# A change to a kernel

A Trainium2 kernel in raw Bass. Each change is traced through the code before it is run; then its result is given, and at the end why.

## The inputs

From the reference program:

~~~python
D_MODEL = 1024
BATCH = 1
SEQ = 256
DEPTH = 1
CHUNK = 64
HEAD_DIM = 64
N_HEADS_SB = 4
N_HEADS_CH = 8
CONV_CH = 256
CONV_WIDTH = 3
N_PREV_CHUNKS = 8
BAND = (N_PREV_CHUNKS + 1) * CHUNK
REL_CLIP = 128
Q_BLOCK = 128
D_SB = N_HEADS_SB * HEAD_DIM
D_CH = N_HEADS_CH * HEAD_DIM
D_MIX = D_SB + D_CH + CONV_CH
D_IN = 3 * D_SB + 3 * D_CH + 3 * CONV_CH
N_OUT_GROUPS = D_MIX // HEAD_DIM
D_FF = ((8 * D_MODEL // 3 + 255) // 256) * 256
EPS = 1e-6
GMLP_WIDTH = 768
GMLP_GROUPS = 4
GMLP_GROUP_DIM = GMLP_WIDTH // GMLP_GROUPS
GMLP_CHUNK = 128
HEADS_PER_GROUP = 4
DILATED_GROUPS = ((128, 1), (512, 4), (2048, 16))
N_ATTN_GROUPS = 3
N_ATTN_HEADS = N_ATTN_GROUPS * HEADS_PER_GROUP
ATTN_WIDTH = N_ATTN_HEADS * HEAD_DIM
ATTN_OUT_WIDTH = HEADS_PER_GROUP * HEAD_DIM
ATTN_BLOCK = 128
ROPE_THETA = 500000.0
ROT_DIM = HEAD_DIM // 4
N_BRANCHES = 2
IN_WIDTH = 2 * GMLP_WIDTH + 3 * ATTN_WIDTH + N_BRANCHES * D_MODEL
D_FF_2 = 2816
_drawn_inputs = setup_inputs
def setup_inputs(seed=0):
    out = dict(first_inputs(seed))
    for name, value in second_inputs(seed + 1).items():
        if name != "x":
            out[name + "_2"] = value
    return out
def setup_inputs(seed=0):
    import zlib
    import numpy as np
    out = dict(_drawn_inputs(seed))
    spreads = {}
    factors = {'q_norm_w': 4.219,
     'k_norm_w': 5.337,
     'out_norm_w': 3.388,
     'ffn_norm_w': 4.665,
     'mix_norm_g_2': 7.198,
     'gmlp_norm_g_2': 27.676,
     'ffn_norm_g_2': 16.537,
     'conv_b_2': 47.222,
     'final_norm_g_2': 8.111,
     'b_spatial_2': 3.419}
    for name, (base, spread) in spreads.items():
        noise = np.random.default_rng([zlib.crc32(name.encode()), seed]).standard_normal(out[name].shape)
        drawn = base * np.exp(spread * noise) if base else spread * noise
        out[name] = __import__('jax').numpy.asarray(drawn.astype(out[name].dtype))
    for name, factor in factors.items():
        out[name] = (out[name] * factor).astype(out[name].dtype)
    return out
~~~

## The kernel

This version passes the check below. Parts that the changes do not touch are left out, as marked.

~~~python
import concourse.bass as bass
from concourse import mybir
import numpy as np
F32 = mybir.dt.float32
F32R = mybir.dt.float32r
I32 = mybir.dt.int32
ALU = mybir.AluOpType
ACT = mybir.ActivationFunctionType
AX = mybir.AxisListType
D = 1024
FF = 2816
NF = FF // 128
KT = D // 128
EPS = 1e-6
BIG = 1.0e30
# ... lines 16 to 18 left out
UNIT = 1024
XT = 264
# ... lines 21 to 57 left out
        units.append([(name, k, c0, 128) for k in range(KT)])
# ... lines 59 to 93 left out
class Queue:
    def __init__(self, sem):
        self.sem, self.count, self.ops, self.seen = sem, 0, [], {}
    def wait(self, *tokens):
        for sem, value in tokens:
            if self.seen.get(sem.name, 0) < value:
                self.seen[sem.name] = value
                self.ops.append((None, sem, value))
    def __call__(self, fn, *tokens, inc=True):
        self.wait(*tokens)
        self.ops.append([fn, inc])
        if inc:
            self.count += 1
            return (self.sem, self.count)
    def mark(self):
        if not self.ops[-1][1]:
            self.ops[-1][1] = True
            self.count += 1
        return (self.sem, self.count)
    def dma(self, sem, value, fn, *tokens):
        self.wait(*tokens)
        self.ops.append((fn, sem))
        return (sem, value)
    def play(self, eng):
        for op in self.ops:
            if op[0] is None:
                eng.wait_ge(op[1], op[2])
            elif op[1] is True:
                op[0](eng).then_inc(self.sem, 1)
            elif op[1] is False:
# ... lines 124 to 126 left out
def two_block_program(nc, T, out):
    units = weight_units()
    NU = len(units)
    NR, NH, LA = 4, 7, 5
# ... lines 131 to 151 left out
    pos_i = M("pos_i", [128, 2], I32)
# ... lines 153 to 159 left out
    xa_h, xa_l = xa[:, :, 0, :], xa[:, :, 1, :]
    xb_at = M.lo
    xb = M("xb", [128, KT, 2, 256], F32R)
    xb_h, xb_l = xb[:, :, 0, :], xb[:, :, 1, :]
# ... lines 164 to 172 left out
    pb = [nc.alloc_psum_tensor(f"bank{i}", [128, 512], F32) for i in range(8)]
    def semaphore(name):
        return nc.alloc_semaphore(f"s_{name}")
    sraw = [semaphore(f"raw{i}") for i in range(NR)]
    P, A, V, G = [Queue(semaphore(n)) for n in ("pe", "act", "dve", "pool")]
    S = Queue(None)
    def mm(o, l, r, start, stop, *w, inc=False):
        return P(lambda e: e.matmul(o, l, r, start=start, stop=stop), *w, inc=inc)
    def mm3(o, lh, ll, rh, rl, first, last, *w):
        mm(o, lh, rh, first, False, *w)
        mm(o, lh, rl, False, False)
        mm(o, ll, rh, False, last)
    def tr(o, i):
        P(lambda e: e.transpose(o, i, ident[:, :]), id_tok, inc=False)
    def act(o, i, f, *w, **kw):
        return A(lambda e: e.activation(o, i, f, **kw), *w)
    def copy(o, i, *w, **kw):
        return act(o, i, ACT.Copy, *w, **kw)
    def vcopy(o, i, *w):
        return V(lambda e: e.tensor_copy(o, i), *w)
    def tt(q, o, a, b, op, *w):
        return q(lambda e: e.tensor_tensor(out=o, in0=a, in1=b, op=op), *w)
    def ts(q, o, a, s1, s2, op0, op1, *w):
        if op1 is None:
            return q(lambda e: e.tensor_scalar(o, a, s1, None, op0=op0), *w)
        return q(lambda e: e.tensor_scalar(o, a, s1, s2, op0=op0, op1=op1), *w)
    def stt(o, a, s, b, op0, op1, *w):
        return V(lambda e: e.scalar_tensor_tensor(out=o, in0=a, scalar=s, in1=b, op0=op0, op1=op1), *w)
    def rsum(o, i, *w):
        return V(lambda e: e.tensor_reduce(o, i, AX.X, ALU.add), *w)
    def reciprocal(o, i, *w):
        return V(lambda e: e.reciprocal(o, i), *w)
    def low(o, src, hi, *w):
        return tt(V, o, src, hi.bitcast(F32), ALU.subtract, *w)
    def low_gain(o, src, gain, hi, *w):
        return stt(o, src, gain, hi.bitcast(F32), ALU.mult, ALU.subtract, *w)
    def memset(o, v, *w):
        return G(lambda e: e.memset(o, v), *w)
    def select(o, pattern, op, fill, base, cm, *w):
        return G(lambda e: e.affine_select(out=o, in_=o, compare_op=op, fill=fill, base=base,
                                           pattern=pattern, channel_multiplier=cm), *w)
    def inv_sqrt(o, i, n, *w):
        return tt(G, o, i, half[:, 0:n], ALU.pow, half_tok, *w)
    def flat(ap):
        return ap.rearrange("p a b -> p (a b)")
# ... lines 218 to 224 left out
    def load_to(c):
        while weights["load"] <= min(c, NU // 2 - 1):
# ... lines 227 to 230 left out
            tok = S.dma(sraw[n % NR], 16 * loads[n % NR],
                        lambda e, n=n, slot=slot: e.dma_start(slot[:, :], T["w"][n - 2]), *split_before)
            raw_tok[2 * n], raw_tok[2 * n + 1] = tok, tok
            weights["load"] += 1
    def load_unit(u):
        c, o = u // 2, slice(u % 2 * UNIT, u % 2 * UNIT + UNIT)
        raw_tok[u] = S.dma(semaphore(f"unit{u}"), 16, lambda e: e.dma_start(raw[c][:, o], T["w"][c - 2][:, o]))
        weights["load"] = c + 1
    def split_half(u, i):
        o = slice(i * 512, i * 512 + 512)
        src = first[:, 2 * u + i, XT:XT + 512]
        h, l = whi[u][:, o], wlo[u][:, o]
        whi_tok[u, i] = copy(h, src, first_tok[2 * u + i])
        wlo_tok[u, i] = wlo_tok[u] = low(l, src, h, whi_tok[u, i])
        weights["split"] = u + 1
    def split_to(u):
        while weights["split"] <= min(u, NU - 1) and not weights["hold"]:
# ... lines 248 to 251 left out
            src = raw[c % NR][:, (n % 2) * UNIT:(n % 2 + 1) * UNIT]
            h, l = whi[n % NH][:, :], wlo[n % NH][:, :]
            used_before = [wfree[n - NH]] if n >= NH else []
            whi_tok[n] = copy(h, src, raw_tok[n], *used_before)
            wlo_tok[n] = low(l, src, h, whi_tok[n])
            weights["split"] += 1
            if n % 2 == 1:
                load_to(c + NR)
    def next_units(n):
        weights["unit"] += n
        return list(range(weights["unit"] - n, weights["unit"]))
    pending = []
    def later(fn):
        pending.append(fn)
    def run_pending():
        now = list(pending)
        pending.clear()
        for fn in now:
            fn()
    def unit(u):
        split_to(u + LA)
        run_pending()
        P.wait(wlo_tok[u])
        return whi[u % NH], wlo[u % NH]
    def release(u):
# ... lines 277 to 289 stand in the diff
        for k in range(KT):
            mm(pb[bank][:, :], h[:, k * 128:k * 128 + 128], flat(x[:, k, :, :]), k == 0, False,
               *(bank_free[bank] if k == 0 else []), *ready(k))
        for k in range(KT):
            mm(pb[bank][:, 0:256], l[:, k * 128:k * 128 + 128], x[:, k, 0, :], False, k == KT - 1)
        return release(u)
    def join(o, bank, p, *w):
        a = copy(o, pb[bank][:, 256:512], p, *w)
        v = tt(V, o, pb[bank][:, 0:256], o, ALU.add, a)
        bank_free[bank] = [v]
        return v
    acc_tok = {}
    def out_unit(u, ts_, lh, ll, first, last, *w, halves=(0, 1)):
        h, l = unit(u)
        for t in ts_:
            for hf in halves:
                bank = 4 + 2 * t + hf
                mm3(pb[bank][:, :], lh[:, t * 128:t * 128 + 128], ll[:, t * 128:t * 128 + 128],
                    h[:, hf * 512:hf * 512 + 512], l[:, hf * 512:hf * 512 + 512], first, last,
                    *(bank_free[bank] if first else []), *w)
                if last:
                    acc_tok[t, hf] = P.mark()
    gain_tok, norm_tok = {}, {"x": [], "xn0": [], "xn1": [], "dst": []}
    ld_row = [semaphore(f"row{i}") for i in range(2)]
    rows = [0, 0]
    def load_gain(slot, name, *w):
        rows[slot] += 1
        gain_tok[name] = S.dma(ld_row[slot], 16 * rows[slot], lambda e: e.dma_start(
            gains[slot][:, :], T[name].broadcast_to([128, D])), *w)
    def add_norm(t, slot, name, to):
        sqs = []
        for hf in range(2):
            bank = 4 + 2 * t + hf
            c = slice(hf * 512, hf * 512 + 512)
            v = tt(V, xres[:, t, c], pb[bank][:, :], xres[:, t, c], ALU.add, acc_tok[t, hf], *norm_tok["x"])
            bank_free[bank] = [v]
            sqs.append(act(to[:, c], xres[:, t, c], ACT.Square, v, *norm_tok[f"xn{hf}"], scale=1.0 / 32,
                           accum_out=ss[:, 2 * t + hf:2 * t + hf + 1]))
        norm_tok["x"] = [sqs[1]]
        if t == 1:
            c = slice(0, 512)
            weighted = tt(V, to[:, c], xres[:, t, c], gains[slot][:, c], ALU.mult, sqs[0], gain_tok[name])
            norm_tok["x"].append(weighted)
        g = ts(G, mean[:, t:t + 1], ss[:, 2 * t:2 * t + 1], ss[:, 2 * t + 1:2 * t + 2], EPS, ALU.add, ALU.add, sqs[1])
        g = inv_sqrt(rstd[:, t:t + 1], mean[:, t:t + 1], 1, g)
        if t == 1:
            norm_tok[t, 0] = copy(to[:, c], to[:, c], g, weighted, scale=rstd[:, t:t + 1])
        for hf in range(t, 2):
            c = slice(hf * 512, hf * 512 + 512)
            norm_tok[t, hf] = stt(to[:, c], xres[:, t, c], rstd[:, t:t + 1], gains[slot][:, c], ALU.mult, ALU.mult,
                                  g, gain_tok[name])
    def norm_transposes(t, dh, dl):
        for hf in range(2):
            bank = 2 + hf
            P.wait(norm_tok[t, hf], *bank_free[bank])
            for i in range(4):
                c = hf * 512 + i * 128
                tr(pb[bank][:, i * 128:i * 128 + 128], xn[:, c:c + 128])
            p = P.mark()
            norm_tok[f"xn{hf}"] = [p]
            src = pb[bank][:, :].rearrange("p (k t) -> p k t", k=4)
            oh = dh[:, 4 * hf:4 * hf + 4, t * 128:t * 128 + 128]
            ol = dl[:, 4 * hf:4 * hf + 4, t * 128:t * 128 + 128]
            a = copy(oh, src, p, *norm_tok["dst"])
            v = low(ol, src, oh, a)
            bank_free[bank] = [v]
            norm_tok["T", t, hf] = v
        if t == 1:
            weights["hold"] = False
    def held_out(held, slot, name, dst):
        n = len(held)
        for i, (u, lh, ll, w) in enumerate(held):
            weights["hold"] = i >= n - 2
            out_unit(u, (0,), lh, ll, False, i == n - 1, *w)
        if dst is None:
            return last_out(held, slot, name)
        add_norm(0, slot, name, xn)
        for i, (u, lh, ll, w) in enumerate(held):
            if i == n - 1 and dst is not None:
                norm_transposes(0, *dst)
# ... lines 370 to 375 left out
    def last_out(held, slot, name):
        gain = gains[slot]
        def squares(t, n, c, *w):
            return act(junk[:, c], xres[:, t, c], ACT.Square, *w, scale=1.0 / 32, accum_out=ss[:, n:n + 1])
        v, sqs = [], []
        for hf in range(2):
            c = slice(hf * 512, hf * 512 + 512)
            v.append(tt(V, xres[:, 0, c], pb[4 + hf][:, :], xres[:, 0, c], ALU.add, acc_tok[0, hf], *norm_tok["x"]))
            sqs.append(squares(0, hf, c, v[hf]))
        for hf in range(2):
            c = slice(hf * 512, hf * 512 + 512)
            product = tt(V, xn[:, c], xres[:, 0, c], gain[:, c], ALU.mult, v[hf], gain_tok[name], *norm_tok[f"xn{hf}"])
        g = ts(G, mean[:, 0:1], ss[:, 0:1], ss[:, 1:2], EPS, ALU.add, ALU.add, *sqs)
        g = inv_sqrt(rstd[:, 0:1], mean[:, 0:1], 1, g)
        for hf in range(2):
            c = slice(hf * 512, hf * 512 + 512)
            norm_tok[0, hf] = copy(xn[:, c], xn[:, c], g, product, scale=rstd[:, 0:1])
        sqs, v = [], []
        for n, (bank, c0, c1) in enumerate(((6, 0, 512), (7, 512, 768), (0, 768, 1024))):
            c = slice(c0, c1)
            for i, (u, lh, ll, w) in enumerate(held):
                h, l = unit(u)
                mm3(pb[bank][:, 0:c1 - c0], lh[:, 128:256], ll[:, 128:256], h[:, c], l[:, c], n == 2 and i == 0,
                    i == HOLD - 1, *(bank_free[bank] if n == 2 else []), *w)
            added = slice(c0, D) if n == 1 else c
            v.append(tt(V, xres[:, 1, added], pb[bank][:, 0:added.stop - c0], xres[:, 1, added], ALU.add, P.mark(),
# ... lines 402 to 405 left out
            else:
                most = ts(G, ss[:, 5:6], ss[:, 2:3], ss[:, 3:4], EPS, ALU.add, ALU.add, *sqs)
                total = V(lambda e: e.tensor_tensor_reduce(
                    junk[:, c], xres[:, 1, c], xres[:, 1, c], 1.0 / D, ss[:, 5:6], ALU.mult, ALU.add, mean[:, 1:2]),
# ... lines 410 to 412 left out
        norm_tok[1, 0] = ts(V, last[:, 0:LAST], last[:, 0:LAST], rstd[:, 1:2], None, ALU.mult, None, g, product)
        norm_tok[1, 1] = copy(last[:, LAST:D], last[:, LAST:D], g, product, scale=rstd[:, 1:2])
    ld = {n: semaphore(n) for n in ("vec", "x", "bias", "ws", "bb", "pos")}
    first_tok = [S.dma(semaphore(f"first{k}"), 16, lambda e, k=k: e.dma_start(first[:, k, :], T["first"][k]))
                 for k in range(KT)]
    vec_tok = S.dma(ld["vec"], 16, lambda e: e.dma_start(vec[:, :], T["vec"]))
# ... lines 419 to 424 left out
    id_tok = select(ident[:, :], [[-1, 128]], ALU.not_equal, 1.0, 0, 1, g)
    N = Arena(phase)
# ... lines 427 to 439 left out
    bias = N("bias", [128, 8, 256])
# ... lines 441 to 448 left out
    tri, negs = [at(wk_at + 512 * i, n, [128, 128]) for i, n in enumerate(("tri", "negs"))]
# ... lines 450 to 452 left out
    dgr_h, dgr_l = [at(N.lo + 1024 * i, f"dgr{p}", [128, 256], F32R) for i, p in enumerate("hl")]
# ... lines 454 to 457 left out
    sb_hl, cv_hl = [[at(o + 2048 * j, f"sq{p}{o}", [128, 512], F32R) for j, p in enumerate("hl")] for o in (qa_at, qta_at)]
# ... lines 459 to 463 left out
    den = N("den", [128, 16])
# ... lines 465 to 469 left out
    g = select(tri[:, :], [[-1, 128]], ALU.is_gt, 0.0, 0, 1, g)
    tri_tok = G(lambda e: e.tensor_copy(tri_r[:, :], tri[:, :]), g)
    g = memset(negs[:, :], -1.0)
    neg_tok = G(lambda e: e.tensor_copy(negs_r[:, :], negs[:, :]), g)
    memset(blk[:, :], 0.0)
    memset(blk[0:64, 0:64], 1.0, (G.sem, G.count))
    g = memset(blk[64:128, 64:128], 1.0)
    blk_tok = G(lambda e: e.tensor_copy(blk_r[:, :], blk[:, :]), g)
    eps_tok = memset(eps[:, :], EPS)
    g = memset(sbmask[:, :, :], 0.0)
    select(sbmask[:, 0, :], [[1, 128]], ALU.is_gt, -BIG, 0, -1, g)
    sbm_tok = select(sbmask[:, 2, :], [[1, 128]], ALU.is_gt, -BIG, 0, -1)
    g = tt(G, qkg[:, :], vec[:, V_QK:V_QK + 1], vec[:, V_QK + 1:V_QK + 2], ALU.mult, vec_tok)
    qkg_tok = ts(G, qkg[:, :], qkg[:, :], 0.125, None, ALU.mult, None, g)
    P.wait(one_tok)
    for _ in range(WARM):
        mm(pb[6][:, 0:128], ones[:, :], ones[:, :], True, True)
    A(lambda e: e.preload_act_table_set("natural_log_exp_and_others"), inc=False)
    xtok, xhi_tok = {}, {}
    for k in range(KT):
        x, gn = first[:, k, 0:256], first[:, k, 256:257]
        xhi_tok[k] = copy(xa_h[:, k, :], x, first_tok[k], scale=gn)
        xtok[k] = low_gain(xa_l[:, k, :], x, gn, xa_h[:, k, :], xhi_tok[k])
        split_half(k // 2, k % 2)
    def first_group(w, banks):
        for k in range(KT):
            u, o = k // 2, slice(k % 2 * 512, k % 2 * 512 + 512)
            h, l = whi[u][:, o], wlo[u][:, o]
            parts = ((xa_h, h, (xhi_tok[k], whi_tok[u, k % 2])), (xa_l, h, (xtok[k],)), (xa_h, l, (wlo_tok[u, k % 2],)))
            for i, (x, m, toks) in enumerate(parts):
                for t in range(2):
                    mm(pb[banks[t]][:, :], x[:, k, t * 128:t * 128 + 128], m, k == 0 and i == 0, k == KT - 1 and i == 2, *toks)
# ... lines 502 to 504 left out
    def square_sum(i):
        k = 4 * i
        a = act(xsq[:, k:k + 4, :], first[:, k:k + 4, 0:256], ACT.Square)
        v = tt(V, xsq[:, k:k + 2, :], xsq[:, k:k + 2, :], xsq[:, k + 2:k + 4, :], ALU.add, a)
        return tt(V, xsq[:, k, :], xsq[:, k, :], xsq[:, k + 1, :], ALU.add, v)
# ... lines 510 to 513 left out
    sq_tok.append(tt(V, xsq[:, 0, :], xsq[:, 0, :], xsq[:, 4, :], ALU.add, *sq_tok))
    split_to(LA + 1)
    def rms_1():
        P.wait(sq_tok[2], one_tok)
        for t in range(2):
            mm(pb[7][:, t:t + 1], xsq[:, 0, t * 128:t * 128 + 128], ones[:, 0:1], True, True)
        v = ts(V, mean[:, 0:2], pb[7][:, 0:2], 1.0 / D, EPS, ALU.mult, ALU.add, P.mark())
        bank_free[7] = [v]
        return inv_sqrt(rstd[:, 0:2], mean[:, 0:2], 2, v)
    sb = {}
    def sb_transposes():
        P.wait(*sb["qk"])
        for half_, bank in ((0, 4), (1, 5)):
            for b in range(2):
                for t in range(2):
                    c, i = b * 256 + t * 128, half_ * 256 + b * 128
                    tr(pb[bank][:, c:c + 128], qa[:, t, i:i + 128])
            p = P.mark()
            if half_ == 0:
                sb["qT"] = copy(flat(qta[:, :, :]), pb[bank][:, :], p, scale=0.125)
                bank_free[bank] = [sb["qT"]]
            else:
                sb["kT"] = vcopy(flat(kta[:, :, :]), pb[bank][:, :], p)
                bank_free[bank] = [sb["kT"]]
    def sb_scores(b):
        scored = []
        for i in range(2):
            q, k, bank = qta[64 * i:64 * i + 64, b, :], kta[64 * i:64 * i + 64, b, :], 4 + i
            mm(pb[bank][:, 0:256], k[:, 0:128], q, True, True, sb["qT"], sb["kT"], *bank_free[bank])
            scored.append(mm(pb[bank][:, 256:384], k[:, 128:256], q[:, 128:256], True, True, inc=True))
        for i in range(2):
            zm, sp, _, _ = wk[4 * i:4 * i + 4]
            v = tt(V, zm[:, :], pb[4 + i][:, 0:384], flat(sbmask[:, :, :]), ALU.add, scored[i], sbm_tok,
                   *sb.get(("out", 2 * b + i - 2), []))
            bank_free[4 + i] = [v]
            a = act(sp[:, :], zm[:, :], ACT.Abs, v)
            a = act(sp[:, :], sp[:, :], ACT.Exp, a, scale=-1.0)
            sb["sp", 2 * b + i] = act(sp[:, :], sp[:, :], ACT.Ln, a, bias=1.0)
        for i in range(2):
            zm, sp, L, gm = wk[4 * i:4 * i + 4]
            sb["L", 2 * b + i] = stt(L[:, :], zm[:, :], 0.0, sp[:, :], ALU.max, ALU.add, sb["sp", 2 * b + i])
            sb["g", 2 * b + i] = stt(gm[:, :], zm[:, :], 0.0, sp[:, :], ALU.min, ALU.subtract)
    def sb_parts(b):
        for i in range(2):
            h, L = 2 * b + i, wk[4 * i + 2]
            sb["Lh", h] = copy(L_h[i][:, :], L[:, :], sb["L", h], sb["g", h])
        for i in range(2):
            h, L = 2 * b + i, wk[4 * i + 2]
            sb["Ll", h] = low(L_l[i][:, :], L[:, :], L_h[i][:, :], sb["Lh", h])
    def sb_after(b):
        for i in range(2):
            h, gm, bank = 2 * b + i, wk[4 * i + 3], 4 + i
            o, hi, lo = pb[bank], L_h[i], L_l[i]
            mm(o[:, 0:384], tri_r[:, :], hi[:, :], True, False, sb["Lh", h], tri_tok, neg_tok, *bank_free[bank])
            mm(o[:, 128:256], negs_r[:, :], hi[:, 256:384], False, False)
            mm(o[:, 0:384], tri_r[:, :], lo[:, :], False, False, sb["Ll", h])
            p = mm(o[:, 128:256], negs_r[:, :], lo[:, 256:384], False, True, inc=True)
            v = tt(V, gm[:, :], o[:, 0:384], gm[:, :], ALU.add, p, sb["g", h])
            bank_free[bank] = [v]
            sb["w", h] = act(gm[:, :], gm[:, :], ACT.Exp, v)
    def sb_out(b):
        for k in range(2):
            for i in range(2):
                h, gm = 2 * b + i, wk[4 * i + 3]
                o = pb[7][64 * i:64 * i + 64, 256 * b + 128 * k:256 * b + 256]
                mm(o, va[:, k, h * 64:h * 64 + 64], gm[:, 256 * k:256 + 128 * k], k == 0, k == 1,
                   sb["w", h], *sb["v"], *bank_free[7])
        sb["out", 2 * b] = sb["out", 2 * b + 1] = [P.mark()]
    def feature_norm(y, ybank, kt, ytoks, sbank, f, hl, z, *free):
# ... lines 583 to 587 left out
        def sums():
            P.wait(*parts, blk_tok, *bank_free[sbank])
# ... lines 590 to 603 left out
        def split():
            src, o = z.rearrange("p (k t) -> p k t", k=2), xb_h[:, kt:kt + 2, :]
# ... lines 606 to 610 left out
    def finish(bank, kt, ptok, den_col=None, den_tok=None):
# ... lines 612 to 614 left out
        src, stok = pb[bank][:, :], ptok
        if den_tok is not None:
            stok = tt(V, by64(y[:, :]), by64(src), over64(rden[:, den_col:den_col + 8]), ALU.mult, ptok, den_tok)
            src = y[:, :]
# ... lines 619 to 626 left out
        def transposed():
            P.wait(*v)
# ... lines 629 to 655 left out
    def ch_transposes(src, dst, toks, what):
        P.wait(*toks)
        for hf in range(2):
            bank = 4 + hf
            P.wait(*bank_free[bank])
# ... lines 661 to 671 left out
    def ch_score(h):
        b, p0, bank, s = h // 2, 64 * (h % 2), 4 + h % 2, wk[h % 4]
        used_before = ch["T", h - 4] if h >= 4 else sb["out", 2] + sb["out", 3]
        q, k = qtb[p0:p0 + 64, b, :], ktb[p0:p0 + 64, b, :]
        mm(pb[bank][:, 0:256], q[:, 128:256], k, True, True, ch["qT", b // 2], ch["kT", b // 2], *bank_free[bank])
        p = mm(pb[bank][:, 256:384], q[:, 0:128], k[:, 0:128], True, True, inc=True)
        for c0, c1, m0, t in ((0, 256, 0, 1), (256, 384, 128, 0)):
            i = (h // 4) * 8 + t * 4 + h % 4
            v = V(lambda e, c0=c0, c1=c1, m0=m0, i=i: e.tensor_tensor_reduce(
                s[:, c0:c1], pb[bank][:, c0:c1], bias[:, h, m0:256], -1.0, BIG, ALU.add, ALU.min,
                nmx[:, i:i + 1]), p, bias_tok, *used_before)
            ch["e", h] = act(s[:, c0:c1], s[:, c0:c1], ACT.Exp, v, bias=nmx[:, i:i + 1], scale=-1.0,
                             accum_out=den[:, i:i + 1])
        bank_free[bank] = [v]
    def ch_probs(h):
        bank, s, pt = 6 + h % 2, wk[h % 4], wk[4 + h % 4]
        used_before = ch["out", h - 4] if h >= 4 else sb["out", 2] + sb["out", 3]
        P.wait(ch["e", h], *bank_free[bank])
        for i in range(3):
            tr(pb[bank][:, i * 128:i * 128 + 128], s[:, i * 128:i * 128 + 128])
        p = P.mark()
        ch["T", h] = [p]
        ch["pT", h] = copy(pt[:, :], pb[bank][:, 0:384], p, *used_before)
        bank_free[bank] = [ch["pT", h]]
    def ch_out(h):
        bank, pt, c, o = 2 + h // 4, wk[4 + h % 4], slice(h * 64, h * 64 + 64), (h % 4) * 64
        o0, o1 = pb[bank][:, o:o + 64], pb[bank][:, 256 + o:256 + o + 64]
        mm(o1, pt[:, 0:128], vb[:, 0, c], True, False, ch["pT", h], *ch["v"], *bank_free[bank])
        mm(o1, pt[:, 128:256], vb[:, 1, c], False, True)
        ch["out", h] = [mm(o0, pt[:, 256:384], vb[:, 0, c], True, True, inc=True)]
    def ch_finish(g):
        v = V(lambda e: e.reciprocal(rden[:, g * 8:g * 8 + 8], den[:, g * 8:g * 8 + 8]), ch["e", 4 * g + 3])
        return finish(2 + g, 2 + 2 * g, ch["out", 4 * g + 3][0], 8 * g, v)
    cv = {}
    def conv_taps(ft):
# ... lines 707 to 709 left out
        v = ts(V, cvy[:, ft, :], cvh[:, ft, :], w[2], None, ALU.mult, None, v)
        v = stt(cvy[:, ft, 1:256], cvh[:, ft, 0:255], w[1], cvy[:, ft, 1:256], ALU.mult, ALU.add, v)
        v = stt(cvy[:, ft, 2:256], cvh[:, ft, 0:254], w[0], cvy[:, ft, 2:256], ALU.mult, ALU.add, v)
        cv["y", ft] = tt(V, cvy[:, ft, :], cvy[:, ft, :], rbc[:, :], ALU.mult, v)
    def conv_unit(n):
        bank, ft = n % 2, n // 2 if n < 4 else n - 4
# ... lines 716 to 724 left out
    def rstd_rows():
        for t in range(2):
            v = ts(V, dgr[:, t, :], ident[:, :], rstd[:, t:t + 1], -1.0, ALU.mult, ALU.mult, id_tok, *rstd_tok)
        parts = []
        def split():
            parts.append(copy(dgr_h[:, :], flat(dgr[:, :, :]), v))
            parts.append(low(dgr_l[:, :], flat(dgr[:, :, :]), dgr_h[:, :], parts[0]))
        later(split)
        def rows():
            P.wait(*parts, neg_tok, *bank_free[7])
            mm(pb[7][:, 0:256], negs_r[:, :], dgr_h[:, :], True, False)
            mm(pb[7][:, 0:256], negs_r[:, :], dgr_l[:, :], False, True)
            a = copy(rbc[:, :], pb[7][:, 0:256], P.mark())
            bank_free[7] = [a]
            cv["r2bc"] = act(r2bc[:, :], rbc[:, :], ACT.Square, a)
        return rows
    def group_1(i, dst):
        w = GROUPS_1[i][1]
        banks = (2 * (i % 2), 2 * (i % 2) + 1)
        for u in next_units(w // 128):
            if i == 0:
                if u == 0:
                    first_group(w, banks)
                p = wfree[u]
            else:
                weights["hold"] = not rstd_tok
                token_unit(u, (0, 1), xa_h, xa_l, banks, lambda k, t: [xtok[k]])
                weights["hold"] = False
                p = release(u)
            if i == 1 and not rstd_tok:
                rstd_tok.append(rms_1())
                split_to(u + LA)
                sb["qk"] = [ts(V, qa[:, t, :], qa[:, t, :], rstd[:, t:t + 1], None, ALU.mult, None, group_tok[0][t],
                               *rstd_tok) for t in range(2)]
            if u == weights["unit"] - 1:
                toks = []
                for t in range(2):
                    scaled = {"scale": rstd[:, t:t + 1]} if i else {}
                    a = copy(dst[:, t, 0:w], pb[banks[t]][:, 0:w], p, *rstd_tok, **scaled)
                    bank_free[banks[t]] = [a]
# ... lines 765 to 775 left out
    bias_ld = S.dma(ld["bias"], 16, lambda e: e.dma_start(bias[:, :, :], T["bias"]))
    bias_tok = memset(bias[0:64, :, 192:256], -BIG, bias_ld)
    for n, _ in enumerate(group_1(2, qb)):
# ... lines 779 to 785 left out
    for n, _ in enumerate(group_1(3, kb)):
# ... lines 787 to 796 left out
    for n, _ in enumerate(group_1(4, vb)):
# ... lines 798 to 816 left out
    norm_tok["x"] = [S.dma(ld["x"], 16, lambda e: e.dma_start(xres[:, :, :], T["x"]), *rstd_tok)]
# ... lines 818 to 856 left out
    cv_squares, cv_sums, cv_scaled, cv_split = feature_norm(
        flat(cvy[:, :, :]), None, 6, [cv["out"]], 0, cvf[:, :], cv_hl, flat(cvy[:, :, :]))
    later(cv_squares)
    us = next_units(KT)
    def mix_1(k):
        return us[k], xb_h[:, k, :], xb_l[:, k, :], [ytok[k]]
# ... lines 863 to 875 left out
    held_out([mix_1(k) for k in range(KT - HOLD, KT)], 0, "ffn_norm_w", (xa_h, xa_l))
    def ffn(x, activation, slot, name, dst, between=lambda f: None):
        xh, xl = x[:, :, 0, :], x[:, :, 1, :]
# ... lines 879 to 885 left out
        gr = [arena(f"gr{name}{i}", [128, 256]) for i in range(2)] if activation is conv_gelu else ga
        plan = [(what, f, next_units({"up": 4, "gu": 2, "g": 1, "dn": 1}[what])) for what, f in ffn_steps()]
        done, htok, utok, g_tok, x_tok, finish_gate = {}, {}, [], {}, {}, {}
# ... lines 889 to 904 left out
        def split_product(f):
            x, h, l = hx[f % 2][:, :], hh[f % 6][:, :], hl[f % 6][:, :]
            a = copy(h, x, x_tok[f], *([done[f - 6]] if f >= 6 else []))
            htok[f] = low(l, x, h, a)
# ... lines 909 to 913 left out
        def ready(k, t=1):
            return [norm_tok["T", t, k // 4]]
        def up_transposes():
            for i in range(2):
                P.wait(*xtoks, *bank_free[i])
                for f in range(2):
                    for t in range(2):
                        c = f * 256 + t * 128
                        tr(pb[i][:, c:c + 128], ux[t][:, (2 * i + f) * 128:(2 * i + f) * 128 + 128])
                utok.append(copy(flat(uf[:, 2 * i:2 * i + 2, :]), pb[i][:, :], P.mark()))
                bank_free[i] = [utok[i]]
        us, xtoks = plan[0][2], []
        for t in range(2):
            for n, u in enumerate(us):
                if t == 0 and n == 3:
                    norm_transposes(1, xh, xl)
                token_unit(u, (t,), xh, xl, (0, 1), ready)
                if t == 1:
                    p = release(u)
            xtoks.append(copy(ux[t][:, :], pb[t][:, :], P.mark()))
            bank_free[t] = [xtoks[t]]
        for what, f, us in plan[1:]:
            if what == "dn":
                if f < NF - HOLD:
                    lh, ll, w = down(f)
                    out_unit(us[0], (0, 1), lh, ll, f == 0, False, *w)
                    done[f] = release(us[0])
                continue
            p = feature_unit(us[0], gate_bank(f), x, ready)
            if f == 0:
                up_transposes()
            gate(f, p)
            if f >= 4:
                up(f, feature_unit(us[1], gate_bank(f) + 1, x, ready))
        while pending:
            run_pending()
        held_out([(us[0], *down(f)) for what, f, us in plan[-HOLD:]], slot, name, dst)
    def silu(f, g, raw_g, v):
        a = act(g[:, :], raw_g[:, :], ACT.Silu, v)
        return a, lambda: a
    def conv_gelu(f, g, raw_g, v):
        w = [vec[:, V_C2 + 3 * f + j:V_C2 + 3 * f + j + 1] for j in range(3)]
        a = act(g[:, :], raw_g[:, :], ACT.Identity, v, scale=w[2], bias=vec[:, V_CB + f:V_CB + f + 1])
        v = stt(g[:, 1:256], raw_g[:, 0:255], w[1], g[:, 1:256], ALU.mult, ALU.add, a)
        v = stt(g[:, 2:256], raw_g[:, 0:254], w[0], g[:, 2:256], ALU.mult, ALU.add, v)
        return v, lambda: act(g[:, :], g[:, :], ACT.Gelu, v)
# ... lines 960 to 986 stand in the diff
    def step(o, a, s1, s2, op0, op1=None, *w):
        return ts(G, o, a, s1, s2, op0, op1, *w, (G.sem, G.count))
    def plus(o, a, b, op=ALU.add):
        return tt(G, o, a, b, op, (G.sem, G.count))
    def nearest(o, a, scale):
        step(o, a, scale, MAGIC, ALU.mult, ALU.add)
        step(o, o, MAGIC, None, ALU.subtract)
    def take(o, a, n, c):
        step(x_, n, -c, None, ALU.mult)
        plus(o, a, x_)
    G(lambda e: e.tensor_copy(posf, pos_i[:, :]), pos_tok)
    for i in range(8):
        step(r_[:, 2 * i:2 * i + 2], posf, float(INV_FREQ[i]), None, ALU.mult)
    nearest(h1, r_, 2.0 ** -16)
    take(c_, r_, h1, 65536.0)
    nearest(m1, c_, 1.0 / 256)
    take(m0, c_, m1, 256.0)
    step(h0, h1, 1.0, None, ALU.mult)
    nearest(h1, h0, 1.0 / 256)
    take(h0, h0, h1, 256.0)
    parts = ((m1, 8), (h0, 16), (h1, 24))
    step(big, m1, 0.0, None, ALU.mult)
    step(small, m1, 0.0, None, ALU.mult)
# ... lines 1010 to 1016 left out
    nearest(n_, m0, 1.0 / TWO_PI)
    take(m0, m0, n_, TP_HI)
    take(m0, m0, n_, TP_LO)
    plus(big, big, small)
    plus(r_, big, m0)
    nearest(n_, r_, 1.0 / TWO_PI)
    take(r_, r_, n_, TP_HI)
    take(r_, r_, n_, TP_LO)
    step(r_, r_, PI_32, -PI_32, ALU.min, ALU.max)
    step(c_, r_, 0.0, None, ALU.max)
    step(x_, r_, 0.0, None, ALU.min)
    plus(c_, x_, c_, ALU.subtract)
    ang_tok = [step(c_, c_, TWO_PI / 4, None, ALU.add)]
    def sines(f):
        if f == 12:
            a = act(rope[:, :, 0, :].rearrange("p t i -> p i t"), ang[:, 1, :].rearrange("p (i t) -> p i t", t=2),
                    ACT.Sin, *ang_tok)
            rope_tok.append(a)
            a = act(rope[:, :, 1, :].rearrange("p t i -> p i t"), ang[:, 0, :].rearrange("p (i t) -> p i t", t=2),
                    ACT.Sin)
            rope_tok.append(a)
    rope_tok = []
    ffn(xa, silu, 1, "mix_norm_g_2", (xb_h, xb_l), sines)
    load_gain(1, "final_norm_g_2", norm_tok[1, 0], norm_tok[1, 1])
    qtok = at(xa_at, "qtok", [128, 2, 768])
    ktok = at(xa_at + 6144, "ktok", [128, 2, 768])
# ... lines 1043 to 1050 stand in the diff
    mx = [K(f"mx{i}", [128, 256]) for i in range(2)]
    mh = [K(f"mh{i}", [128, 256], F32R) for i in range(6)]
    ml = [K(f"ml{i}", [128, 256], F32R) for i in range(6)]
    N.lo = max(N.lo, K.lo)
    N2 = Arena(phase, phase + 24 * 1024)
    vtok = N2("vtok", [128, 2, 768])
    zv = N2("zv", [128, 2, 768])
    rtmp = N2("rtmp", [128, 4, 96])
    uT = N2("uT", [128, 6, 256])
    yy = [N("yy0", [128, 512]), N("yy1", [128, 512]), N2("yy2", [128, 512])]
    dmin = N("dmin", [128, 16])
    dden = N("dden", [128, 8])
    drec = N("drec", [128, 8])
    vst = N("vst", [128, 6])
    ready_x = lambda k, t: [norm_tok["T", t, k // 4]]
    done = {}
    def group_2(i, dst, c0, func=ACT.Copy):
        w = GROUPS_2[i][1]
        banks = (2 * i % 3, (2 * i + 1) % 3)
        us = next_units(w // 128)
        if i == 0:
            for n, u in enumerate(us):
                if n == 3:
# ... lines 1074 to 1080 stand in the diff
                for t in range(2):
                    a = act(dst[:, t, c0:c0 + w], pb[banks[t]][:, 0:w], func, p)
                    bank_free[banks[t]] = [a]
                    done[i].append(a)
            yield
    rotated = []
    def rotate(x, toks, h0=0, h1=12):
        n, r = h1 - h0, list(rotated)
        for t in range(2):
            x3 = by64(x[:, t, :])[:, h0:h1, :]
            x1, x2 = x3[:, :, 0:8], x3[:, :, 8:16]
            cos, sin = [rope[:, t, j, :].unsqueeze(1).broadcast_to([128, n, 8]) for j in range(2)]
            m = [rtmp[:, j, 0:8 * n].rearrange("p (h d) -> p h d", d=8) for j in range(4)]
            for j, (a, b) in enumerate(((x1, cos), (x2, sin), (x1, sin), (x2, cos))):
                g = tt(G, m[j], a, b, ALU.mult, *toks, *rope_tok, *r)
            tt(G, x1, m[0], m[1], ALU.subtract, g)
            g = tt(G, x2, m[2], m[3], ALU.add)
            r = [g]
        rotated[:] = r
        return r
    def qk_transposes(src, dst, b, bank, toks, scale):
        P.wait(*toks, *bank_free[bank])
        for i in range(2):
# ... lines 1104 to 1182 stand in the diff
        for t in range(2):
            junk = flat(uT[:, 3 * t:3 * t + 3, :])
            junk_tok.append(act(junk, zv[:, t, :], ACT.Square, *done[6], *done[7], scale=768.0 ** -0.5,
                            accum_out=vst[:, t:t + 1]))
        g = ts(G, vst[:, 2:4], vst[:, 0:2], EPS, None, ALU.add, None, *junk_tok)
        g = inv_sqrt(vst[:, 4:6], vst[:, 2:4], 2, g)
        return [ts(V, zv[:, t, :], zv[:, t, :], vst[:, 4 + t:5 + t], None, ALU.mult, None, g) for t in range(2)]
    mixed_tok, junk_tok = {}, []
    def token_mix(i, toks):
        bank = 4 + i
        P.wait(ws_tok, *toks, *bank_free[bank])
        for c in (2 * i, 2 * i + 1):
            for t in range(2):
                o = (c % 2) * 256 + t * 128
                ga, gb = c * 128 // 192, (c * 128 + 64) // 192
                if ga == gb:
                    mm(pb[bank][:, o:o + 128], zv[:, t, c * 128:c * 128 + 128], ws[:, ga, :], True, True)
                else:
                    mm(pb[bank][0:64, o:o + 128], zv[:, t, c * 128:c * 128 + 64], ws[:, ga, :], True, True)
                    mm(pb[bank][64:128, o:o + 128], zv[:, t, c * 128 + 64:c * 128 + 128], ws[:, gb, :], True, True)
        mixed_tok[i] = P.mark()
    gated, gelu_tok = {}, {}
    def token_gelu(i):
        pair = flat(uT[:, 2 * i:2 * i + 2, :])
        gelu_tok[i] = act(pair, pair, ACT.Gelu, u_tok[i])
    def token_read(i):
        bank, y = 4 + i, yy[i]
        for c in (2 * i, 2 * i + 1):
            o = (c % 2) * 256
            v = stt(y[:, o:o + 256].rearrange("p (t s) -> p t s", t=2),
                    pb[bank][:, o:o + 256].rearrange("p (t s) -> p t s", t=2), vec[:, V_GG + c:V_GG + c + 1],
                    bb[:, c, :].unsqueeze(1).broadcast_to([128, 2, 128]), ALU.mult, ALU.add, mixed_tok[i], bb_tok)
        bank_free[bank] = [v]
        gated[i] = v
    def token_product(i):
        y = yy[i][:, :]
        gated[i] = tt(V, y, y, flat(uT[:, 2 * i:2 * i + 2, :]), ALU.mult, gated[i], gelu_tok[i])
    def token_split(i):
        o, src = xa_h[:, 2 * i:2 * i + 2, :], yy[i][:, :].rearrange("p (k t) -> p k t", k=2)
        c = copy(o, src, gated[i])
        branch_tok.append(low(xa_l[:, 2 * i:2 * i + 2, :], src, o, c))
    u_tok = {}
    def u_unit(c):
        bank = (1, 0, 2, 0, 1, 2)[c]
        p = feature_unit(next_units(1)[0], bank, xb, lambda k: ready_x(k, 0) + ready_x(k, 1))
        u_tok[c // 2] = join(uT[:, c, :], bank, p, *junk_tok)
    for i, (dst, c0) in enumerate(((qtok, 0), (qtok, 512))):
        for _ in group_2(i, dst, c0):
            pass
    qr = rotate(qtok, done[0] + done[1])
    for n, _ in enumerate(group_2(2, ktok, 0)):
        if n == 3:
            qT_tok = [qk_transposes(qtok, qt, 2 * i, 4 + i, qr, -0.125) for i in range(3)]
    kr = rotate(ktok, done[2], 0, 8)
    for _ in group_2(3, ktok, 512):
        pass
    kr = kr + rotate(ktok, done[3], 8, 12)
    for n, _ in enumerate(group_2(4, vtok, 0)):
        if n == 2:
            kT_tok = [qk_transposes(ktok, kt, 2 * i, b, kr, None) for i, b in enumerate((7, 4, 5))]
        elif n == 3:
            dl_scores(0)
    for n, _ in enumerate(group_2(5, vtok, 512)):
        if n == 1:
            dl_probs(0)
    for n, _ in enumerate(group_2(6, zv, 0, ACT.Gelu)):
# ... lines 1249 to 1256 left out
    for n, _ in enumerate(group_2(7, zv, 512, ACT.Gelu)):
# ... lines 1258 to 1288 left out
    def merge_gate(d):
        for b, u in enumerate(next_units(2)):
            bank = b
            p = feature_unit(u, bank, xb, lambda k: [])
            v = join(sg[d % 4][:, 256 * b:256 * b + 256], bank, p, *sum_tok.get(d - 4, []))
# ... lines 1294 to 1296 left out
    def merge(d):
        u = next_units(1)[0]
        h, l = unit(u)
        P.wait(*branch_tok)
        for k in range(KT):
            bank = 2 + k // 6
            mm(pb[bank][:, :], h[:, k * 128:k * 128 + 128], flat(xa[:, k, :, :]), k in (0, 6), False,
               *(bank_free[bank] if k in (0, 6) else []))
        for k in range(KT):
            mm(pb[2 + k // 6][:, 0:256], l[:, k * 128:k * 128 + 128], xa[:, k, 0, :], False, k in (5, 7))
        p = release(u)
        for b in range(2):
            v = join(mt[:, 256 * b:256 * b + 256], 2 + b, p, *sum_tok.get(d - 1, []))
        v = tt(V, mt[:, :], mt[:, :], sg[d % 4][:, :], ALU.mult, v, sg_tok[d])
        x, h, l = mx[d % 2], mh[d % 6][:, :], ml[d % 6][:, :]
        v = tt(V, x[:, :], mt[:, 0:256], mt[:, 256:512], ALU.add, v)
        sum_tok[d] = [v]
        a = copy(h, x[:, :], v, *out_done.get(d - 6, []))
        m_tok[d] = low(l, x[:, :], h, a)
# ... lines 1316 to 1328 left out
    held_out(held, 0, "ffn_norm_g_2", (xb_h, xb_l))
    ffn(xb, conv_gelu, 1, "final_norm_g_2", None)
    ends = []
    for t in range(2):
        for hf in range(2):
            c = slice(hf * 512, hf * 512 + 512) if t == 0 else (slice(0, LAST), slice(LAST, D))[hf]
            s = semaphore(f"out{t}{hf}")
            src = (xn if t == 0 else last)[:, c]
            ends.append((A if t == 1 and hf == 1 else S).dma(
                s, 16, lambda e, src=src, t=t, c=c: e.dma_start(out[:, t, c], src), norm_tok[t, hf]))
    S.wait(*ends)
    play(nc, S, P, A, V, G)
def play(nc, S, P, A, V, G):
    with nc.Block() as block:
# ... lines 1343 to 1355 left out
        def _(e):
            G.play(e)
def host_layout(I):
    def tiles(v):
        return v.reshape(-1, 128).T
    units = weight_units()
    w = np.empty((len(units) // 2, 128, 2, UNIT), np.float32)
    for u, pieces in enumerate(units):
# ... lines 1364 to 1380 left out
    return {
# ... lines 1382 to 1385 left out
        "bias": I["rel_bias"][0][:, rel].transpose(1, 0, 2),
# ... lines 1387 to 1392 left out
        "pos": I["positions_2"].reshape(2, 128).T,
# ... lines 1394 to 1408 left out
~~~

## The check

Each version is built for the chip and then run in the instruction-level simulator with its race detector on. The run must end, and the outputs must be finite and agree with the reference within bounds. A version can fail by a data race, a semaphore race, a deadlock, NaN or inf, wrong values, a read of memory that it has not written, or a refusal by the build. The simulator fills memory that was never written with NaN and refuses most reads of bytes that still belong to an earlier tile. The race detector takes semaphore waits and drains, with what follows from them, as order. Queue order serves between TensorE's matmuls and transposes, except in the row-tile case below; on another engine it does not order a compute instruction's write after an earlier compute instruction's read, whatever the distance. It also counts as data races, when nothing orders them, two engines on one PSUM bank and 32-partition quadrant, reads included; two matmuls from different row tiles of one tiling mode into one bank and quadrant; and two Pool instructions in which different Q7 cores both read or both write the same 16 partitions, the cores being counted from each operand's start partition. A wait on an engine's compute instruction covers its earlier compute instructions. Most reads of SBUF or PSUM bytes last written under another tensor's name are refused, padding included.

## Change 1, to the kernel above

~~~diff
--- before.py
+++ after.py
@@ -277,13 +277,14 @@
         wfree[u] = P.mark()
         return wfree[u]
     bank_free = {i: [] for i in range(8)}
-    def token_unit(u, ts_, xh, xl, banks, ready):
+    def token_unit(u, ts_, xh, xl, banks, ready, parity=False):
         h, l = unit(u)
         w = units[u][0][3]
         for t in ts_:
+            rows = slice(t, 256, 2) if parity else slice(t * 128, t * 128 + 128)
             for i, (_, k, _, _) in enumerate(units[u]):
                 first = bank_free[banks[t]] if k == 0 else []
-                mm3(pb[banks[t]][:, 0:w], xh[:, k, t * 128:t * 128 + 128], xl[:, k, t * 128:t * 128 + 128],
+                mm3(pb[banks[t]][:, 0:w], xh[:, k, rows], xl[:, k, rows],
                     h[:, i * w:(i + 1) * w], l[:, i * w:(i + 1) * w], k == 0, k == KT - 1, *first, *ready(k, t))
     def feature_unit(u, bank, x, ready):
         h, l = unit(u)
@@ -960,27 +961,32 @@
     C = Arena(phase + 24 * 1024)
     ws = C("ws", [128, 4, 128])
     bb = C("bb", [128, 6, 128])
-    dmask = C("dmask", [128, 3, 256])
-    dist_i = C("dist_i", [128, 256], I32)
-    dist = C("dist", [128, 256])
-    rnd = C("rnd", [128, 256])
+    dmask = C("dmask", [128, 2, 4, 128])
+    dist_i = C("dist_i", [128, 128], I32)
+    dist = C("dist", [128, 128])
+    rnd = C("rnd", [128, 128])
     after_mix = [norm_tok[1, 1], norm_tok[1, 0]]
     ws_ld = S.dma(ld["ws"], 16, lambda e: e.dma_start(ws[:, :, :], T["ws"]), *after_mix)
     bb_tok = S.dma(ld["bb"], 16, lambda e: e.dma_start(bb[:, :, :], T["bb"]))
     load_gain(0, "ffn_norm_g_2")
     G.wait(*after_mix)
     ws_tok = select(ws[:, :, :], [[0, 4], [1, 128]], ALU.is_ge, 0.0, 0, -1, ws_ld)
-    g = G(lambda e: e.iota(dist_i[:, :], [[-1, 256]], base=128, channel_multiplier=1))
+    g = G(lambda e: e.iota(dist_i[:, :], [[-1, 128]], base=0, channel_multiplier=1))
     g = G(lambda e: e.tensor_copy(dist[:, :], dist_i[:, :]), g)
-    memset(dmask[:, 0, :], 0.0)
-    for i, step in ((1, 4.0), (2, 16.0)):
+    memset(dmask[:, :, 0:2, :], 0.0)
+    for i, step in ((2, 2.0), (3, 8.0)):
         r = ts(G, rnd[:, :], dist[:, :], 1.0 / step, MAGIC, ALU.mult, ALU.add, g)
         r = ts(G, rnd[:, :], rnd[:, :], MAGIC, step, ALU.subtract, ALU.mult, r)
         r = tt(G, rnd[:, :], rnd[:, :], dist[:, :], ALU.subtract, r)
         r = ts(G, rnd[:, :], rnd[:, :], 0.0, -BIG, ALU.is_equal, ALU.mult, r)
-        g = ts(G, dmask[:, i, :], rnd[:, :], BIG, None, ALU.add, None, r)
-    g = select(dmask[:, :, :], [[0, 3], [-1, 256]], ALU.is_ge, BIG, 128, 1, g)
-    dmask_tok = select(dmask[:, 0, :], [[1, 256]], ALU.is_ge, BIG, 0, -1, g)
+        for t in range(2):
+            g = ts(G, dmask[:, t, i, :], rnd[:, :], BIG, None, ALU.add, None, r)
+    for t in range(2):
+        for b in range(2):
+            g = select(dmask[:, t, b, :], [[-2, 128]], ALU.is_ge, BIG, t - b, 2, g)
+            g = select(dmask[:, t, b, :], [[2, 128]], ALU.is_ge, BIG, 128 - t + b, -2, g)
+        g = select(dmask[:, t, 2:4, :], [[0, 2], [-1, 128]], ALU.is_ge, BIG, 0, 1, g)
+    dmask_tok = g
     pos_tok = S.dma(ld["pos"], 16, lambda e: e.dma_start(pos_i[:, :], T["pos"]))
     r_, c_, h1, h0, m1, m0, big, small, n_, x_ = [ang[:, i, :] for i in range(10)]
     posf = ang[:, 10, 0:2]
@@ -1043,8 +1049,8 @@
     N = Arena(C.lo)
     qt = N("qt", [128, 6, 256])
     kt = N("kt", [128, 6, 256])
-    sc = [N(f"sc{i}", [128, 768]) for i in range(2)]
-    pt = [N(f"pt{i}", [128, 768]) for i in range(2)]
+    sc = [N(f"sc{i}", [128, 512]) for i in range(2)]
+    pt = [N(f"pt{i}", [128, 512]) for i in range(2)]
     K = Arena(C.lo)
     sg = [K(f"sg{i}", [128, 512]) for i in range(4)]
     mt = K("mt", [128, 512])
@@ -1074,7 +1080,7 @@
                     norm_transposes(1, xb_h, xb_l)
                 token_unit(u, (0,), xb_h, xb_l, banks, ready_x)
         for u in us:
-            token_unit(u, (1,) if i == 0 else (0, 1), xb_h, xb_l, banks, ready_x)
+            token_unit(u, (1,) if i == 0 else (0, 1), xb_h, xb_l, banks, ready_x, dst is vtok)
             p = release(u)
             if u == us[-1]:
                 done[i] = []
@@ -1104,79 +1110,65 @@
             for t in range(2):
                 tr(pb[bank][:, i * 256 + t * 128:i * 256 + t * 128 + 128], src[:, t, (b + i) * 128:(b + i) * 128 + 128])
         p = P.mark()
+        o = dst[:, b:b + 2, :].rearrange("p c (a i) -> p c a i", a=2)
+        x = pb[bank][:, :].rearrange("p (c i a) -> p c a i", c=2, a=2)
         if scale is not None:
-            r = copy(flat(dst[:, b:b + 2, :]), pb[bank][:, :], p, scale=scale)
+            r = [copy(o[:, c], x[:, c], p, scale=scale) for c in range(2)][1]
         else:
-            r = vcopy(flat(dst[:, b:b + 2, :]), pb[bank][:, :], p)
+            r = [vcopy(o[:, c], x[:, c], p) for c in range(2)][1]
         bank_free[bank] = [r]
         return r
     STEPS = [(p, t) for p in range(2) for t in (1, 0)]
     dl = {}
     def dl_scores(m):
         p, t = STEPS[m]
-        w = 256 if t else 128
         scored = {}
         for g in range(3):
+            c = slice((0, 256, 384)[g], (256, 384, 512)[g])
+            keys = slice(0, 256) if g == 0 else slice(t * 128, t * 128 + 128)
             for i in range(2):
                 r = slice(64 * i, 64 * i + 64)
-                bank, c = (4 + 2 * i + g // 2, 256 * (g % 2)) if t else (5 + 2 * i, 128 * g)
-                scored[i] = mm(pb[bank][:, c:c + w], qt[r, 2 * g + p, t * 128:t * 128 + 128], kt[r, 2 * g + p, 0:w],
-                               True, True, *qT_tok, *kT_tok, *(bank_free[bank] if c == 0 else []), inc=g == 2)
+                scored[i] = mm(pb[4 + 2 * i][:, c], qt[r, 2 * g + p, t * 128:t * 128 + 128], kt[r, 2 * g + p, keys],
+                               True, True, *qT_tok, *kT_tok, *(bank_free[4 + 2 * i] if g == 0 else []), inc=g == 2)
         for i in range(2):
-            s, b0, b1, n = sc[i], 4 + 2 * i, 5 + 2 * i, 2 * m + i
-            m0, m1 = dmin[:, 2 * n:2 * n + 1], dmin[:, 2 * n + 1:2 * n + 2]
-            den, inv = dden[:, n:n + 1], drec[:, n:n + 1]
-            turned = dl.get(("T", m - 1, i), [])
-            def least(o, i, mask, start, res, *w):
-                return V(lambda e: e.tensor_tensor_reduce(o, i, mask, 1.0, start, ALU.add, ALU.min, res), *w)
-            if t:
-                v = least(s[:, 0:512], pb[b0][:, :], flat(dmask[:, 0:2, :]), BIG, m0, scored[i], dmask_tok, *turned)
-                bank_free[b0] = [v]
-                v = least(s[:, 512:768], pb[b1][:, 0:256], dmask[:, 2, :], m0, m1, v)
-            else:
-                v = least(s[:, 0:384].rearrange("p (g k) -> p g k", g=3),
-                          pb[b1][:, 0:384].rearrange("p (g k) -> p g k", g=3), dmask[:, :, 128:256], BIG, m1,
-                          scored[i], dmask_tok, *turned)
-            bank_free[b1] = [v]
-            a = act(s[:, 0:3 * w], s[:, 0:3 * w], ACT.Exp, v, bias=m1, scale=-1.0, accum_out=den)
+            s, bank, n = sc[i][:, :], 4 + 2 * i, 2 * m + i
+            least, den, inv = [x[:, n:n + 1] for x in (dmin, dden, drec)]
+            v = V(lambda e, s=s, bank=bank, least=least: e.tensor_tensor_reduce(
+                s, pb[bank][:, :], flat(dmask[:, t, :, :]), 1.0, BIG, ALU.add, ALU.min, least),
+                scored[i], dmask_tok, *dl.get(("T", m - 1, i), []))
+            bank_free[bank] = [v]
+            a = act(s, s, ACT.Exp, v, bias=least, scale=-1.0, accum_out=den)
             dl["e", m, i] = (a, den, inv)
         for i in range(2):
             a, den, inv = dl["e", m, i]
             v = reciprocal(inv, den, a)
-            dl["p", m, i] = ts(V, sc[i][:, 0:3 * w], sc[i][:, 0:3 * w], inv, None, ALU.mult, None, v)
+            dl["p", m, i] = ts(V, sc[i][:, :], sc[i][:, :], inv, None, ALU.mult, None, v)
     def dl_probs(m):
-        t = STEPS[m][1]
-        nb = 6 if t else 3
         for i in range(2):
-            P.wait(dl["p", m, i])
-            for bank, b0, b1 in ((4 + 2 * i, 0, min(nb, 4)), (5 + 2 * i, 4, nb)):
-                if b0 >= b1:
-                    continue
-                P.wait(*bank_free[bank])
-                for b in range(b0, b1):
-                    tr(pb[bank][:, (b - b0) * 128:(b - b0) * 128 + 128], sc[i][:, b * 128:b * 128 + 128])
-                p = P.mark()
-                d, o = pt[i][:, b0 * 128:b1 * 128], pb[bank][:, 0:(b1 - b0) * 128]
-                r = (copy if b0 == 0 and (t or i == 0) else vcopy)(d, o, p, *dl.get(("out", m - 1), []))
-                bank_free[bank] = [r]
-                dl["pT", m, i, b0] = r
+            bank = 5 + 2 * i
+            P.wait(dl["p", m, i], *bank_free[bank])
+            for b in range(4):
+                c = slice(b * 128, b * 128 + 128)
+                tr(pb[bank][:, c], sc[i][:, c])
+            p = P.mark()
+            dl["pT", m, i] = (vcopy if i else copy)(pt[i][:, :], pb[bank][:, :], p, *dl.get(("out", m - 1), []))
+            bank_free[bank] = [dl["pT", m, i]]
             dl["T", m, i] = [p]
     def dl_out(m):
         p, t = STEPS[m]
-        kts = 2 if t else 1
-        for g in range(3):
-            for k in range(kts):
-                b = g * kts + k
-                for i in range(2):
-                    c = (4 * g + 2 * p + i) * 64
-                    mm(pb[3][64 * i:64 * i + 64, p * 256 + t * 128:p * 256 + t * 128 + 128], vtok[:, k, c:c + 64],
-                       pt[i][:, b * 128:b * 128 + 128], b == 0, b == 3 * kts - 1, dl["pT", m, i, 0 if b < 4 else 4],
-                       *done[4], *done[5], *(bank_free[3] if m == 0 else []))
+        for b, (g, k) in enumerate(((0, 0), (0, 1), (1, t), (2, t))):
+            for i in range(2):
+                c = (4 * g + 2 * p + i) * 64
+                mm(pb[3][64 * i:64 * i + 64, p * 256 + t * 128:p * 256 + t * 128 + 128], vtok[:, k, c:c + 64],
+                   pt[i][:, b * 128:b * 128 + 128], b == 0, b == 3, dl["pT", m, i],
+                   *done[4], *done[5], *(bank_free[3] if m == 0 else []))
         dl["out", m] = [P.mark()]
     def dl_finish():
-        o, src = xa_h[:, 6:8, :], pb[3][:, :].rearrange("p (k t) -> p k t", k=2)
-        a = copy(o, src, *dl["out", 3])
-        branch_tok.append(low(xa_l[:, 6:8, :], src, o, a))
+        src = pb[3][:, :].rearrange("p (k a i) -> p k i a", k=2, a=2)
+        o, ol = [x[:, 6:8, :].rearrange("p k (i a) -> p k i a", a=2) for x in (xa_h, xa_l)]
+        copies = [copy(o[:, k], src[:, k], *dl["out", 3]) for k in range(2)]
+        lows = [low(ol[:, k], src[:, k], o[:, k], copies[k]) for k in range(2)]
+        branch_tok.append(lows[1])
         bank_free[3] = [branch_tok[-1]]
     branch_tok = []
     def v_norm():
~~~

### Trace

1. The hunks, in the diff's order.
 - `token_unit` gains `parity`: the stationary slice becomes `slice(t, 256, 2)`. It touches `xh`, `xl` and `banks[t]`.
 - `dmask` becomes [128, 2, 4, 128]; `dist_i`, `dist` and `rnd` become 128 wide. The iota, the rounding steps and the selects change, all on Pool.
 - `sc` and `pt` shrink from 768 to 512 columns.
 - `group_2` passes `dst is vtok` as the parity.
 - `qk_transposes` evacuates each bank by two permuting copies into `qt` or `kt`.
 - `dl_scores` uses banks 4 and 6 only, with one masked minimum per head.
 - `dl_probs` uses banks 5 and 7 only, with four transposes and one copy per head.
 - `dl_out` runs four blocks per step into bank 3.
 - `dl_finish` makes two ACT copies and two DVE subtractions from bank 3 into `xa_h` and `xa_l`.

2. Parity slice. For t=0 the rows are tokens 0, 2, ..., 254, and for t=1 they are 1, 3, ..., 255, which is 128 columns each. Is the second token half ready when t=0 reads it? `ready_x(k, 0)` names only half 0. However, group 0 has already put `norm_tok["T", 1, ...]` waits on the PE queue through its t=1 units, before groups 4 and 5. The sequencer passes those waits first, so the reads are ordered. The step of 2 on the free dimension lies along one partition, and dim 0 is unchanged.

3. Mask values. For group 0, query p and key j are tokens 2p+t and 2j+b. The first select keeps `t - b + 2p - 2j >= 0`, which is causality. The second keeps `128 - t + b - 2p + 2j >= 0`, which is distance at most 128. The old limits, column minus p at least 0 with distance 128 + p - column, are the same. For dilations 4 and 16, equal parity gives true distance 2(p-j), so the steps 2.0 and 8.0 on p-j are right. Keys of the other parity never qualify. The largest distance, 254, lies inside both windows.

4. Mask ordering on Pool. At i=2 both `dmask[:, t, 2, :]` writes wait on `r`, and `g` is the later one. At i=3 the first write to `rnd` waits on that `g`, which covers both reads. The zero memset's own token is not kept, but the first select waits on a later Pool instruction. Each later select waits on the preceding `g`, and `dmask_tok` is the last. All 2 x 4 x 128 columns are written: blocks 0 and 1 by the memset, 2 and 3 by the loops. This closes.

5. Space and overlays. C changes from 768 + 3 x 256 = 1536 words for these tensors to 1024 + 3 x 128 = 1408, so it shrinks by 512 bytes. N's `qt`, `kt`, `sc` and `pt` fall from 24576 to 20480 bytes, while K stays at 8192 + 2048 + 2048 + 6144 + 6144 = 24576. `N.lo = max(N.lo, K.lo)` keeps `yy` clear of K. Now `mh` covers `sc0`, `sc1` and `pt0`, and `ml` covers `pt1` first. Could `mh` be written too early? `merge` does `P.wait(*branch_tok)`, and a `branch_tok` entry follows `dl["out", 3]`, after the last reads of `pt`. `mh` follows that PE work through `join` and DVE. This closes.

6. Query and key permutation. `x` reads bank column c*256 + 2i + a, and `o` writes column a*128 + i, so `qt` and `kt` hold even tokens first. Two copies run on one engine, and the returned token is the second, which covers the first. The bank is freed on that token. No second engine touches the bank in between.

7. Scores. For each i, columns 0:256, 256:384 and 384:512 fill one 2 KiB bank. The two row tiles (partitions 0 and 64) go to banks 4 and 6, so there is no row-tile conflict. Every matmul starts its own group and none accumulates, so clearing the bits costs nothing. The DVE minimum reads 512 PSUM columns and one SBUF mask, which is one PSUM input, as the Trainium skill's PSUM page requires. Waits on `("T", m - 1, i)` guard `sc`. `t` is constant within the call, so the lambda captures the right mask. Calls in the omitted lines 1249 to 1288 are not visible; their interleaving with `token_mix` is not judged.

8. Probabilities and output. Bank 5 or 7 takes four 128-column transposes; one engine evacuates each, after `("out", m - 1)`. In `dl_out` the blocks (0,0), (0,1), (1,t), (2,t) match the score columns and the parity rows of `vtok`. Each i has its own 64 output partitions, with start at b=0 and stop at b=3. Earlier results keep their data when a later group clears bits. This closes.

9. `dl_finish`, values. `src` reads column k*256 + a*128 + i and writes token 2i+a, which undoes the permutation. The shapes are [128, 128, 2] on both sides, so the values are right.

10. `dl_finish`, order. The old code was `a = copy(o, src, ...)` then `low(..., a)`: a single ACT read of bank 3, then a DVE read waiting for it. The new code issues on ACT `copies[0]` (count n) and `copies[1]` (n+1). On DVE it issues `lows[0]`, waiting for n, and `lows[1]`, waiting for n+1. What orders `lows[0]` against `copies[1]`? `lows[0]` passes its wait as soon as `copies[0]` finishes, and `copies[1]` waits only on `dl["out", 3]`, a PE token. No ACT instruction waits on DVE between them. An earlier DVE wait on ACT cannot have exceeded n, because n+1 was only just created.

11. The memory those two share: `copies[1]` reads columns 256:512 of `pb[3]` and `lows[0]` reads columns 0:256 of it, both over all 128 partitions. The Trainium skill's PSUM page says ScalarE-read with VectorE-read on one bank and quadrant collides, even at disjoint columns. The check counts reads too. Splitting by k does not separate banks, since one [128, 512] fp32 bank holds both halves. This is a bank conflict that no semaphore closes.

12. Weighing. The mask, permutation, overlays and score banks trace clean. The unseen interleaving of banks 4 to 7 is only a possibility. The unordered pair in `dl_finish` is missing an edge on every schedule, since `low(ol[:, k], src[:, k], o[:, k], copies[k])` waits for its own copy alone. The forecast is a race report on PSUM bank 3 between ACT's second copy and DVE's first subtraction; the numbers would otherwise agree.

Verdict before the run: it fails with a data race (chance of passing: 5 in 100).

### Result

The version failed with a data race.

~~~text
PsumBankConflict: PSUM bank conflict (core 0): DVE READ(bank3) and the earlier Activation READ(bank3) both use PSUM bank 3, partitions 0-31, and nothing orders them: the earlier instruction is Activation instruction #384 and engine DVE is only synchronized with Activation instructions through #383.
Prior Instruction I-5173 : ACT Activation out=[dt.float32r@xa_76_set+3584:[[4096, 128], [1, 256]]] in=[dt.float32@bank3_set+256:[[512, 128], [1, 128], [128, 2]], 0, 1, 0] func=ActivationFunctionType.Copy  update:S[s_act]++1
Current Instruction I-6428 : DVE TensorTensor wait:S[s_act]>=383 out=[dt.float32r@xa_76_set+3328:[[4096, 128], [1, 256]]] in=[dt.float32@bank3_set:[[512, 128], [1, 128], [128, 2]], dt.float32@xa_76_set+3072:[[4096, 128], [1, 256]]] op=AluOpType.subtract  update:S[s_dve]++1
~~~

## Trying a fix

Steps 10 and 11 found this. Activation #384 is `copies[1]`, reading bank 3 from column 256; the DVE subtraction from column 0 is `lows[0]`, whose wait of 383 covers only `copies[0]`. Both subtractions must wait on the second copy, which covers the first.

~~~diff
--- before.py
+++ after.py
@@ -1168,5 +1168,5 @@
         o, ol = [x[:, 6:8, :].rearrange("p k (i a) -> p k i a", a=2) for x in (xa_h, xa_l)]
         copies = [copy(o[:, k], src[:, k], *dl["out", 3]) for k in range(2)]
-        lows = [low(ol[:, k], src[:, k], o[:, k], copies[k]) for k in range(2)]
+        lows = [low(ol[:, k], src[:, k], o[:, k], copies[1]) for k in range(2)]
         branch_tok.append(lows[1])
         bank_free[3] = [branch_tok[-1]]
~~~

With the wait on `copies[1]`, both ACT reads of bank 3 finish before DVE reads it, and the first copy's output is ready too. No count, space total or value changes, and ACT waits for nothing new, so no deadlock arises here. The paired copies in `qk_transposes` stay on one engine each. The remaining risk is a fault in the omitted calls around banks 4 to 7, or a numerical slip that the race report hid. Chance of passing: 88 in 100.

The patched version passed the check.

The run confirms that the changed wait clears the race report and that the values agree; the patched version was not run on a chip. The patch cures the fault. It gives up only the overlap of `lows[0]` with `copies[1]`, which is the conflict itself, and keeps the split by `k`. "Both subtractions must wait on the second copy" is too strong: making `copies[1]` wait for `lows[0]` would also order the pair.

## Why change 1 failed

The deciding rule stands in the check and on the Trainium skill's PSUM page: two engines on one bank and 32-partition quadrant conflict, reads included. Before the change, one `copy` read both halves and the one `low` waited for it.

A chip would be harmed where the reads overlap, as they likely do, both being released around the end of the first copy. The page measures such reads raising `PSUM_COLLISION` and mostly returning wrong data.

The trace in hindsight. Steps 10 and 11 decided it, and both hold. Recounted: K takes 8192 + 2048 + 2048 + 6144 + 6144 = 24576 bytes, N's four tensor groups fall to 6144 + 6144 + 4096 + 4096 = 20480, and the mask tensors shrink by 128 words, 512 bytes.

Step 7 left the interleaving of banks 4 to 7 in left-out lines unjudged. The patched version keeps the score, probability and output lines and passes, so in the simulator that doubt and the mask values are settled. No second fault appeared.

To carry over. When one PSUM read is split into per-half copies on ACT and per-half subtractions on DVE, check that every subtraction is ordered, one way or the other, against every copy that reads the same bank and quadrant. Disjoint columns of one bank and quadrant do not separate two engines, even for reads.
